# A change to a kernel

A Trainium2 kernel in raw Bass. Each change is traced through the code before it is run; then its result is given, and at the end why.

## The inputs

From the reference program:

~~~python
D_MODEL = 2048
BATCH = 1
SEQ = 1024
DEPTH = 2
DEC_BATCH = 8
DEC_SEQ = 1
PAST_LEN = 8192
PAGE_SIZE = 128
N_A_LAYERS = DEPTH // 2
N_B_LAYERS = DEPTH - N_A_LAYERS
LRU_WIDTH = D_MODEL
LRU_BLOCKS = 8
LRU_BLOCK_W = LRU_WIDTH // LRU_BLOCKS
CONV_W = 4
LRU_C = 8.0
HEAD_DIM = 64
N_Q_HEADS = D_MODEL // HEAD_DIM
N_KV_HEADS = 8
GROUP = N_Q_HEADS // N_KV_HEADS
ATT_WIDTH = N_Q_HEADS * HEAD_DIM
KV_WIDTH = N_KV_HEADS * HEAD_DIM
WINDOW = 128
BLOCK = WINDOW
N_BUCKETS = 32
MAX_DISTANCE = 128
RMS_EPS = 1e-6
NEG_INF = -1e30
kernel_name = "yoco_rglru_swa_sink_decoder_step"
_drawn_inputs = setup_inputs
def setup_inputs(seed: int = 0) -> dict:
    key = jax.random.key(seed)
    ks = jax.random.split(key, 32)
    def nrm(k, shape, scale):
        return jax.random.normal(k, shape, jnp.float32) * scale
    win_rows = min(WINDOW, PAST_LEN)
    u = jax.random.uniform(ks[10], (N_A_LAYERS, LRU_WIDTH), jnp.float32, 0.9, 0.999)
    s = u ** (1.0 / LRU_C)
    a_lambda = jnp.log(s) - jnp.log1p(-s)
    return {
        "x_prompt": nrm(ks[0], (BATCH, SEQ, D_MODEL), 1.0),
        "x_sample": nrm(ks[1], (DEC_BATCH, DEC_SEQ, D_MODEL), 1.0),
        "state_conv": nrm(ks[2], (N_A_LAYERS, DEC_BATCH, CONV_W - 1, LRU_WIDTH), 1.0),
        "state_h": nrm(ks[3], (N_A_LAYERS, DEC_BATCH, LRU_WIDTH), 0.5),
        "cache_k": nrm(ks[4], (DEC_BATCH, win_rows, N_KV_HEADS, HEAD_DIM), 1.0),
        "cache_v": nrm(ks[5], (DEC_BATCH, win_rows, N_KV_HEADS, HEAD_DIM), 1.0),
        "a_norm_pre": 1.0 + nrm(ks[6], (N_A_LAYERS, D_MODEL), 0.05),
        "a_norm_post": 1.0 + nrm(ks[7], (N_A_LAYERS, D_MODEL), 0.05),
        "a_w_in": nrm(ks[8], (N_A_LAYERS, D_MODEL, 2 * LRU_WIDTH), D_MODEL ** -0.5),
        "a_conv_w": nrm(ks[9], (N_A_LAYERS, CONV_W, LRU_WIDTH), CONV_W ** -0.5),
        "a_conv_b": nrm(ks[11], (N_A_LAYERS, LRU_WIDTH), 0.02),
        "a_w_r": nrm(ks[12], (N_A_LAYERS, LRU_BLOCKS, LRU_BLOCK_W, LRU_BLOCK_W), LRU_BLOCK_W ** -0.5),
        "a_b_r": nrm(ks[13], (N_A_LAYERS, LRU_WIDTH), 0.02),
        "a_w_i": nrm(ks[14], (N_A_LAYERS, LRU_BLOCKS, LRU_BLOCK_W, LRU_BLOCK_W), LRU_BLOCK_W ** -0.5),
        "a_b_i": nrm(ks[15], (N_A_LAYERS, LRU_WIDTH), 0.02),
        "a_lambda": a_lambda,
        "a_w_out": nrm(ks[16], (N_A_LAYERS, LRU_WIDTH, D_MODEL), LRU_WIDTH ** -0.5),
        "kv_norm": 1.0 + nrm(ks[17], (D_MODEL,), 0.05),
        "w_kv": nrm(ks[18], (D_MODEL, 2 * KV_WIDTH), D_MODEL ** -0.5),
        "b_norm_pre": 1.0 + nrm(ks[19], (N_B_LAYERS, D_MODEL), 0.05),
        "b_norm_post": 1.0 + nrm(ks[20], (N_B_LAYERS, D_MODEL), 0.05),
        "b_w_qg": nrm(ks[21], (N_B_LAYERS, D_MODEL, 2 * ATT_WIDTH), D_MODEL ** -0.5),
        "b_sinks": nrm(ks[22], (N_B_LAYERS, N_Q_HEADS), 1.0),
        "b_w_out": nrm(ks[23], (N_B_LAYERS, ATT_WIDTH, D_MODEL), ATT_WIDTH ** -0.5),
        "rel_bias_table": nrm(ks[24], (N_BUCKETS, N_Q_HEADS), 0.5),
    }
def setup_inputs(seed=0):
    import zlib
    import numpy as np
    out = dict(_drawn_inputs(seed))
    spreads = {}
    factors = {'a_b_r': 8.0, 'a_b_i': 7.35, 'b_sinks': 7.483}
    for name, (base, spread) in spreads.items():
        noise = np.random.default_rng([zlib.crc32(name.encode()), seed]).standard_normal(out[name].shape)
        drawn = base * np.exp(spread * noise) if base else spread * noise
        out[name] = __import__('jax').numpy.asarray(drawn.astype(out[name].dtype))
    for name, factor in factors.items():
        out[name] = (out[name] * factor).astype(out[name].dtype)
    return out
~~~

## The kernel

This version passes the check below. Parts that the changes do not touch are left out, as marked.

~~~python
from contextlib import ExitStack
import concourse.bass as bass
import concourse.mybir as mybir
import numpy as np
F32 = mybir.dt.float32
F32R = mybir.dt.float32r
ALU = mybir.AluOpType
ACT = mybir.ActivationFunctionType
AXX = mybir.AxisListType.X
P = 128
D = 2048
SEQ = 1024
# ... lines 13 to 19 left out
BLK = 128
NBLK = SEQ // BLK
# ... lines 22 to 30 left out
BW = 3 * BLK
# ... lines 32 to 39 left out
def bucket_one_hot():
# ... lines 41 to 47 left out
    for j in range(BLK, 2 * BLK):
        row[b[2 * BLK - 1 - j], j] = 1.0
# ... lines 50 to 55 left out
def program(nc, t, ctx):
    def sb(name, shape, dt=F32, where=ctx):
        return where.enter_context(nc.sbuf_tensor(name, shape, dt))
# ... lines 59 to 67 left out
    bias_blk = dram("bias_blk", (NH, BLK, 2 * BLK))
# ... lines 69 to 102 left out
    sxs = sb("sxs", [P, 2, 16], where=z)
    spt = sb("spt", [P, 4, KT], where=z)
    z.close()
    z = ExitStack()
    u = sb("u", [P, 4 + NT], where=z)
    cv = sb("cv", [P, 2, NT], where=z)
    gs = sb("gs", [P, NT], where=z)
    h = sb("h", [P, 2, NT], where=z)
    rc = sb("rc", [P, 2, NT], where=z)
    g1 = u[:, 3:3 + NT]
    csp = sb("csp", [P, 2, 2, 2, TG], F32R, where=z)
    z.close()
    z = ExitStack()
    acc = sb("acc", [P, NT], where=z)
    stg = sb("stg", [P, 4, 2, NT], where=z)
    rows = sb("rows", [NOC, D], where=z)
    z.close()
    z = ExitStack()
    k1 = sb("k1", [P, NT], where=z)
    vn = sb("vn", [P, NBLK, 2, 2, HD], F32R, where=z)
    q = sb("q", [P, 2, NT], where=z)
    qa = sb("qa", [P, 4 * BLK], F32R, where=z)
    qb = sb("qb", [P, 4 * BLK], F32R, where=z)
    gb = sb("gb", [P, NT], where=z)
    bb = sb("bb", [P, 2, 2, 2 * BLK], where=z)
    pp = sb("pp", [P, 2, 2, 2 * BLK], where=z)
    pt = sb("pt", [P, 2, 2 * BLK], F32R, where=z)
    ptl = sb("ptl", [P, 2, 2 * BLK], F32R, where=z)
    kvo = sb("kvo", [P, 2, P], where=z)
    ol = sb("ol", [P, 2 * BLK], where=z)
    mx = sb("mx", [P, 6, 2], where=z)
    qz = sb("qz", [P, NB * 72], where=z)
    sbias = sb("sbias", [HD, P], where=z)
    sx = sb("sx", [HD, 6], where=z)
    z.close()
    fin = stg[:, 2:4].rearrange("p a b n -> p (a b n)")
    kcv = k1[:, 0:SEQ].rearrange("p (b n) -> p b n", n=P)
    kst = raw[:, 0:2].rearrange("p a b c -> p (a b) c")
    sp_, spT = kvo[0:HD, 0, :], kvo[:, 1, 0:HD]
    qzd = qz[:].rearrange("p (b s) -> p b s", s=72)
    ps = ctx.enter_context(nc.psum_tensor("ps", [P, 8, 512], F32))
    SETS = (0, 3)
    OC_BANKS = (2, 5, 6, 7)
    FIRST = [(c, kq) for pair in ((0, 1), (2,), (3,)) for c in ((1, 0, 2) if pair == (3,) else (0, 2, 1)) for kq in pair]
    FIRST_BANK = (0, 3, 6)
    FIRST_DONE = [max(n for n, (c, _) in enumerate(FIRST) if c == m) + 1 for m in range(3)]
    X0, X1 = 6, 7
    S = {n: sem(n) for n in (
        "held const_in par_in tab_in x_in0 x_in1 x_in2 x_in3 x_turned par_mm par_turned x_squared x_squared2 w_gain0 x_hi x_lo w_gain x_sum xt_out "
        "dve_step act_step bias_mm bias_sb bias_out blk_out root_in root_done diag diag_mm rstd_ready tab_ready raw0 "
# ... lines 153 to 159 stand in the diff
    RAW = [S[f"raw{i}"] for i in range(NQ)]
    G1_SLOTS = (2, 3, 2, 3)
    CREDIT = NQ
    Q_O1 = 16 * A_ITERS
    Q_O1B = Q_O1 + 64
    Q_B = Q_O1B + 64
    Q_O2 = Q_B + 160
    Q_O2B = Q_O2 + 64
    RAW_O1B = [n * A_ITERS + KT for n in (4, 4, 5, 5)]
    RAW_O2B = [n + KT + 10 * B_ITERS + KT for n in RAW_O1B]
    Q_END = Q_O2B + 64
    C_O1, C_B, C_O2 = Q_O1 // NQ, Q_B // NQ, Q_O2 // NQ
    W_O1 = A_SPLITS * A_ITERS
    W_O1B = W_O1 + 64
    W_B = W_O1B + 64
    W_O2 = W_B + 160
    W_O2B = W_O2 + 64
    RA, RB = 640, NT - 640
    HALF = RA // 2
    HEAD, TAIL = ((0, HALF), (HALF, HALF)), ((RA, RB),)
    A_COLS = tuple((g * TG, TG) for g in range(GROUPS))
    B_COLS = HEAD + TAIL
    X1_AT = [3 + n * 11 // KT for n in range(KT)]
    FIN_AT = [4 + n * 11 // KT for n in range(KT)]
    def grp(g):
        return slice(g * TG, (g + 1) * TG)
    def hold(eng, s, v):
        eng.wait_ge(s, v)
        eng.sem_inc(S["held"], 1)
    def chunk_done(eng, c):
        eng.wait_ge(S["w_used"], c * NQ + NQ + CREDIT)
    class Chain:
        def __init__(self, eng, s, base=0, per=0, i=0):
            self.eng, self.s, self.base, self.per, self.i, self.n = eng, s, base, per, i, 0
        def step(self, op):
            op.then_inc(self.s, 1)
            self.n += 1
        def wait(self):
            self.eng.wait_ge(self.s, self.i * self.per + (self.base + self.n))
        def link(self, op):
            self.step(op)
            self.wait()
        def end(self, iters=1):
            assert not self.per or self.n == self.per, self.n
            return self.base + (self.per * iters if self.per else self.n)
    w_in = t["a_w_in"][0].rearrange("(k p) n -> p k n", p=P)
    w_r = t["a_w_r"][0].rearrange("n (k p) c -> n p k c", p=P)
    w_i = t["a_w_i"][0].rearrange("n (k p) c -> n p k c", p=P)
    w_oa = t["a_w_out"][0].rearrange("(k p) n -> p k n", p=P)
    w_kv = t["w_kv"].rearrange("(k p) n -> p k n", p=P)
# ... lines 210 to 212 left out
    ATT_AT = [3, 4, 6, 8]
    Q_CHUNK, G_CHUNK = [2, 3, 5, 7], [4, 6, 8, 9]
    NBC = len(B_CHUNKS)
    block = ctx.enter_context(nc.Block())
    @block.sync
    def _(sp):
# ... lines 219 to 237 left out
        sp.dma_start(t["sample_conv"][0, :, 0:2, :], t["state_conv"][0, :, 1:3, :]).then_inc(S["state_out"], 16)
# ... lines 239 to 292 left out
        def group(i, first):
            for c, (what, j) in enumerate(B_CHUNKS):
# ... lines 295 to 298 left out
                if c == 5:
                    if not first:
                        sp.wait_ge(S["smp_dve"], i * 3 - 2)
                    for r0, n, j0 in ((1, P - 1, BLK), (0, 1, 2 * BLK - 1)):
# ... lines 303 to 337 left out
        sp.wait_ge(S["state_out"], 16 * 5)
# ... lines 339 to 345 left out
    def _(pool):
        pool.sem_inc(S["w_split"], CREDIT)
        pool.memset(ones[:], 1.0).then_inc(S["ones_ready"], 1)
        def split(slot, loads, free, count, gain, k0, also=None, gained=None, scaled=None):
# ... lines 350 to 356 left out
            hi, lo, w = wsp[:, slot, 0], wsp[:, slot, 1], raw[:, slot]
            if gain is None:
                pool.tensor_copy(hi, w).then_inc(S["w_hi"], 1)
                hold(pool, S["w_hi"], count)
                pool.tensor_tensor(lo, w, hi.bitcast(F32), ALU.subtract).then_inc(S["w_split"], 1)
# ... lines 362 to 370 left out
            pool.tensor_tensor(lo, w, hi.bitcast(F32), ALU.subtract).then_inc(S["w_split"], 1)
# ... lines 372 to 378 left out
        def block_splits(i, first):
            n = i * A_SPLITS
            for c in range(3):
                for j in range(NQ):
                    if first and c == 0:
                        first_gain(j)
                        hi, lo, w = wsp[:, j, 0], wsp[:, j, 1], raw[:, j]
                        pool.tensor_copy(hi, w).then_inc(S["w_hi"], 1)
                        hold(pool, S["w_hi"], j + 1)
                        pool.tensor_tensor(lo, w, hi.bitcast(F32), ALU.subtract).then_inc(S["w_split"], 1)
# ... lines 389 to 415 left out
        def group(i, chunks):
            for c in chunks:
                for j in range(NQ):
                    n = i * 40 + (c * NQ + j + 1)
                    hold(pool, RAW[j], (i * NBC + (c + 1 + loads[j])) * 16)
                    hi, lo, w = wsp[:, j, 0], wsp[:, j, 1], wland[:, j]
# ... lines 422 to 430 left out
                    pool.tensor_tensor(lo, w, hi.bitcast(F32), ALU.subtract).then_inc(S["w_split"], 1)
# ... lines 432 to 440 left out
    def _(pe):
# ... lines 442 to 481 left out
        def gemm(c, w0, which, ready, parts=None, slots=range(NQ), order=range(NQ),
# ... lines 483 to 489 left out
            for j in range(NQ):
# ... lines 491 to 494 left out
                if j == 0 and scored is not None:
# ... lines 496 to 498 left out
                    hold(pe, S["s_read"], scored)
# ... lines 500 to 589 left out
        out_chunk(3 + C_O1, 3 * NQ + W_O1, 1, HEAD)
        pe.wait_ge(S["oc_ready"], 1)
        pe.wait_ge(S["psum_read"], C_O1 + 5)
        for k in range(KT):
            op = pe.transpose(ps[0:NOC, OC_BANKS[k // 4], (k % 4) * P:(k % 4 + 1) * P], ocols[:, k, :], ident[:])
        op.then_inc(S["oc_turned"], 1)
        with pe.Fori(2, O_ITERS) as i:
            for m in range(2):
                out_chunk(i * 2 + m + C_O1, i * 8 + m * NQ + W_O1, m, HEAD)
        for m in range(KT):
            out_chunk(m + KT + C_O1, m * NQ + W_O1B, m % 2, TAIL)
            if m == 0:
                pe.wait_ge(S["oc_sb"], 1)
                range_sum(1, HEAD, X0)
            if m == KT - 2:
                range_sum(2, HEAD, X0)
        def opening():
            def products(j, groups):
                for k in range(QK):
                    for n, (wh, xh) in enumerate(((0, 0), (0, 1), (1, 0))):
                        for g in groups:
                            at, w = B_COLS[g]
                            op = pe.matmul(ps[:, g, 0:w], wsp[:, j, wh, k, :], xsp[:, j * QK + k, xh, at:at + w],
                                           start=(j == 0 and k == 0 and n == 0), stop=(j == NQ - 1 and k == QK - 1 and n == 2))
                return op
            pe.wait_ge(S["psum_read"], C_B + 1)
            pe.wait_ge(S["x1_lo"], KT)
            for j in range(NQ):
                pe.wait_ge(S["w_split"], W_B + j + 1 + CREDIT)
                products(j, (0, 1))
                if j == 0:
                    range_sum(3, TAIL, 3)
            for j in range(NQ):
                for k in range(j * QK, j * QK + QK):
                    pe.wait_ge(S["x1_sq"], KT + k + 1)
                    pe.matmul(ps[:, X1, 0:RB], ones[:], stg[:, k // 2 % 2, k % 2, 0:RB], start=(k == 0), stop=(k == KT - 1))\
                        .then_inc(S["x1_sum"], 1)
                pe.wait_ge(S["x1_lo"], KT + j * QK + QK)
                products(j, (2,)).then_inc(S["w_used"], 1)
        def scores(i, j, b, bank):
            n = i * 32 + j * NBLK + b
            pe.wait_ge(S["s_read"], n + 1)
            if b % 2 == 0:
                pe.wait_ge(S["q_lo"], i * 16 + (j * 4 + b // 2 + 1))
            if b == 0 and j in (0, 2):
                pe.wait_ge(S["ke_lo"], i * 2 + (j // 2 + 1))
            lo, ring = max(b - 1, 0) * BLK, slice(b % 4 * BLK, b % 4 * BLK + BLK)
            for hf, queries in enumerate((qa, qb)):
                for n, ke in enumerate((keh, kel)):
                    op = pe.matmul(ps[:, bank + hf, (BLK if b == 0 else 0):2 * BLK], queries[:, ring], ke[:, lo:(b + 1) * BLK],
                                   start=(n == 0), stop=(n == 1))
# ... lines 641 to 647 stand in the diff
                pe.wait_ge(S["v_lo"], i + 1)
            for hf in range(2):
                for kt in range(1 if b == 0 else 0, 2):
                    op = pe.transpose(ps[:, X0, (hf * 2 + kt) * P:(hf * 2 + kt + 1) * P],
                                      pp[:, b % 2, hf, kt * P:(kt + 1) * P], ident[:])
            op.then_inc(S["p_turned"], 1)
        def mix(i, j, b):
            n = i * 32 + j * NBLK + b
            pe.wait_ge(S["pt_lo"], n + 2)
            pe.wait_ge(S["o_read"], n + 1)
            first = 1 if b == 0 else 0
            for kt in range(first, 2):
                v = vn[:, b - 1 + kt, j // 2].rearrange("p v d -> p (v d)")
                for part, p in enumerate((pt[:, :, :], ptl[:, :, :])):
                    op = pe.matmul(ps[:, X1, 0:2 * BLK], v, p[:, :, kt * P:(kt + 1) * P],
                                   start=(kt == first and part == 0), stop=(kt == 1 and part == 1))
            op.then_inc(S["o_done"], 1)
        def turn_kv(i):
            pe.wait_ge(S["psum_read"], i * NBC + C_B + 4)
            pe.wait_ge(S["pt_lo"], i * 32 + 1)
            pe.wait_ge(S["o_read"], i * 32 + 1)
            for b in range(NBLK):
                op = pe.transpose(ps[:, X0 + b // 4, (b % 4) * P:(b % 4 + 1) * P], gb[:, b * BLK:(b + 1) * BLK], ident[:])
            pe.transpose(ps[0:NB, 3, 0:P], gb[:, SEQ:NT], ident[:])
            pe.transpose(ps[:, 3, P:2 * P], k1[:, SEQ - BLK:SEQ], ident[:])
            op = pe.transpose(ps[0:NB, 3, 2 * P:3 * P], k1[:, SEQ:NT], ident[:])
            op.then_inc(S["v_turned"], 1)
        def sample_turn(i):
            pe.wait_ge(S["o_read"], i * 32 + 33)
            pe.wait_ge(S["pt_lo"], i * 32 + 33)
            pe.wait_ge(S["smp_k_in"], i * 32 + 32)
            for b in range(NB):
                op = pe.transpose(ps[:, X0 + b // 4, (b % 4) * P:(b % 4 + 1) * P], kcv[:, b, :], ident[:])
            op.then_inc(S["smp_pe"], 1)
        def sample_scores(i):
            pe.wait_ge(S["smp_q"], i * 4 + 4)
            pe.wait_ge(S["smp_act"], i * 4 + 2)
            for b in range(NB):
                op = pe.matmul(ps[0:HD, X0, 0:P], qz[:, b * HD:(b + 1) * HD], kst[:, b, :], start=(b == 0), stop=(b == NB - 1))
            op.then_inc(S["smp_pe"], 1)
        def sample_probs(i):
            hold(pe, S["smp_dve"], i * 3 + 2)
            pe.transpose(ps[:, X0, P:P + HD], sp_, ident[0:HD, 0:HD]).then_inc(S["smp_pe"], 1)
        def sample_mix(i):
            pe.wait_ge(S["smp_act"], i * 4 + 4)
            pe.wait_ge(S["smp_v_in"], i * 32 + 32)
            for b in range(NB):
                op = pe.matmul(ps[:, X1, b * NB:(b + 1) * NB], kcv[:, b, :], spT[:, b * NB:(b + 1) * NB], start=True, stop=True)
            op.then_inc(S["smp_pe"], 1)
        def body(i, first):
            parts = [{} for _ in range(NBC)]
            def at(slot, f):
                parts[slot // 8].setdefault(slot % 8, []).append(f)
# ... lines 701 to 704 left out
            for j, c in enumerate(ATT_AT):
                for b in range(NBLK):
                    at(c * 8 + b + 3, lambda j=j, b=b: mix(i, j, b))
            for j, c in enumerate(ATT_AT):
                for b in range(NBLK):
                    at(c * 8 + b + 2, lambda j=j, b=b: turn(i, j, b))
            for j, c in enumerate(ATT_AT):
                bank = SETS[(c + 1) % 2]
                for b in range(NBLK):
                    at(c * 8 + b, lambda j=j, b=b, bank=bank: scores(i, j, b, bank))
            for c in range(NBC):
# ... lines 716 to 719 left out
                if c - 1 in ATT_AT:
                    scored = i * 32 + ATT_AT.index(c - 1) * NBLK + NBLK + 1
# ... lines 722 to 727 left out
        def final_turn(k, n):
# ... lines 729 to 731 left out
            blocks = RA // BLK if n < KT else NBLK - RA // BLK
            for b in range(blocks):
                op = pe.transpose(ps[:, b0 + b // 4, (b % 4) * P:(b % 4 + 1) * P], slot[:, b * BLK:(b + 1) * BLK], ident[:])
# ... lines 735 to 756 left out
    def _(act):
# ... lines 758 to 762 left out
        act.sem_inc(S["pt_ready"], 1)
# ... lines 764 to 778 left out
        def params_read():
            act.wait_ge(S["par_mm"], 1)
            for n in range(2):
                act.activation(prm[:, n * 8:n * 8 + 8, :].rearrange("p a b -> p (a b)"), ps[:, n, 0:8 * NROW], ACT.Copy)\
                    .then_inc(S["par_turned"], 1)
            act.wait_ge(S["par_turned"], 2)
        def x_high(n):
            w = P if n < 8 else NB
            for j in range(NQ):
                act.wait_ge(S["x_turned"], n * NQ + j + 1)
                act.activation(xsp[:, j * QK:(j + 1) * QK, 0, n * P:n * P + w],
                               ps[:, 4 + j, 0:QK * P].rearrange("p (k c) -> p k c", k=QK)[:, :, 0:w], ACT.Copy)\
# ... lines 791 to 795 left out
        def gain(i, c, j):
# ... lines 797 to 799 left out
            for k in range(QK):
                w = raw[:, slot, k, :]
                op = act.activation(w, w, ACT.Copy, scale=prm[:, j * QK + k, R_GPRE:R_GPRE + 1])
# ... lines 803 to 824 left out
        act.activation(spt[:, 1, :], spt[:, 0, :], ACT.Exp, scale=-1.0).then_inc(S["root_done"], 1)
        act.wait_ge(S["bias_out"], 16)
        act.dma_start(bias_blk[:, :, :], bass.AP(bias_row.tensor, BLK - 1, [[BW, NH], [-1, BLK], [1, 2 * BLK]]))\
            .then_inc(S["blk_out"], 16)
        def conv_hi(i, g):
            act.activation(csp[:, g % 2, 0, :, :], cv[:, :, grp(g)], ACT.Copy).then_inc(S["conv_hi"], 1)
        def gate_tanh(src, n, which, cols=A_COLS):
            for g, (at, w) in enumerate(cols):
                act.wait_ge(S["gs_ready"], n * GROUPS + g + 1)
                act.activation(ps[:, SETS[which] + g, 0:w], src[:, at:at + w], ACT.Tanh, scale=0.5)\
                    .then_inc(S["gt_ready"], 1)
        def restage(loaded, cols, quarters, tiles=QK):
            for kq in quarters:
                act.wait_ge(LAND[kq], loaded)
                for k in range(kq * QK, kq * QK + tiles):
                    act.activation(xsp[:, k, 0, 0:cols], land[:, k, 1, 0:cols], ACT.Copy).then_inc(S["stage_hi"], 1)
        A_STEPS = 12
        def recurrent(i, last):
# ... lines 843 to 857 left out
            for g in range(GROUPS):
                for m in range(2):
# ... lines 860 to 863 left out
                    act.activation(hm, ps[:, X0, 0:TG], ACT.Tanh, bias=hbr[:, bass.ds(k, 1)], scale=0.5).then_inc(S["r_read"], 1)
                    hold(act, S["ri_done"], u0 + 3)
                    act.activation(ps[:, X1, 0:TG], ps[:, X1, 0:TG], ACT.Tanh, bias=hbi[:, bass.ds(k, 1)], scale=0.5)\
                        .then_inc(S["i_turned"], 1)
                    hold(act, S["r_read"], i * 6 + g * 2 + m + 2)
                    own.step(act.activation(rc[:, m, grp(g)], hm, ACT.Exp, bias=nsp4[:, bass.ds(k, 1)], scale=nsp4[:, bass.ds(k, 1)]))
                    hold(act, S["act_step"], i * A_STEPS + own.n)
                    own.step(act.activation(hm, hm, ACT.Tanh, bias=sp2[:, bass.ds(k, 1)], scale=sp2[:, bass.ds(k, 1)]))
# ... lines 872 to 889 left out
            if last:
# ... lines 891 to 893 left out
                for m in range(2):
                    act.wait_ge(S["y_ready"], i * 2 + m + 1)
                    act.activation(xsp[:, KT - 2 + m, 0, :], (gs[:], g1)[m], ACT.Copy).then_inc(S["stage_hi"], 1)
# ... lines 897 to 903 left out
        def split_hi(loads, q0, m, j):
            act.wait_ge(RAW[j], 16 * (loads[j] + m + 1))
            act.wait_ge(S["w_used"], m * NQ + j - NQ + q0 + 1 + CREDIT)
            act.activation(wsp[:, j, 0], raw[:, j], ACT.Copy).then_inc(S["w_hi2"], 1)
        def out_read(c_base, done, c, cols, first=None):
# ... lines 909 to 917 left out
            for g, (at, w) in enumerate(cols):
                act.activation(stg[:, slot, 0, at:at + w], ps[:, bank + g, 0:w], ACT.Copy)
# ... lines 920 to 924 left out
        def first_pass(c_base, done, lo):
            with act.Fori(lo, O_ITERS - 1) as i:
                for m in range(2):
# ... lines 928 to 931 left out
                    for g, (at, w) in enumerate(HEAD):
                        act.activation(stg[:, m, 0, at:at + w], ps[:, SETS[m] + g, 0:w], ACT.Copy)
# ... lines 934 to 947 left out
        def x1_tile(k, n):
# ... lines 949 to 951 left out
            act.activation(xsp[:, k, 0, at:at + w], x1, ACT.Copy).then_inc(S["x1_hi"], 1)
# ... lines 953 to 964 left out
        act.wait_ge(S["oc_turned"], 1)
        for n in range(4):
            op = act.activation(rows[:, n * 512:(n + 1) * 512], ps[0:NOC, OC_BANKS[n], :], ACT.Copy)
        op.then_inc(S["oc_sb"], 1)
        act.wait_ge(S["oc_sb"], 1)
        act.dma_start(t["prompt_conv"][0, 0], rows[0:3, :]).then_inc(S["state_out"], 16)
        act.dma_start(t["sample_conv"][0, :, 2, :], rows[3:11, :]).then_inc(S["state_out"], 16)
        act.dma_start(t["prompt_h"][0], rows[11:12, :]).then_inc(S["state_out"], 16)
        act.dma_start(t["sample_h"][0], rows[12:20, :]).then_inc(S["state_out"], 16)
# ... lines 974 to 994 left out
                head_loads(m + 1, 0, x_t)
        roots(6, [ps[:, 3, 0:RB]])
        for k in range(KT):
            x1_tile(k, k + KT)
        roots(7, [rstd[:, RA:NT]])
        pk = t["prompt_k"].rearrange("a r h d -> (a r) (h d)")
        pv = t["prompt_v"].rearrange("a r h d -> (a r) (h d)")
        sk = t["sample_k"].rearrange("b o h d -> (b o) (h d)")
        sv = t["sample_v"].rearrange("b o h d -> (b o) (h d)")
        def keys_values(i):
            act.wait_ge(S["v_turned"], i + 1)
            act.wait_ge(S["kv_out"], i * 64 + 64)
            for n in range(2):
                act.activation(vn[:, n * 4:n * 4 + 4, :, 0, :], ps[:, X0 + n, :].rearrange("p (b e d) -> p b e d", e=2, d=HD), ACT.Copy)
            act.activation(kvo[:, 0, :], ps[:, X1, 3 * P:4 * P], ACT.Copy).then_inc(S["v_hi"], 1)
            act.activation(ol[HD:HD + NB, 0:P], ps[0:NB, 3, 0:P], ACT.Copy)
            act.activation(kvo[:, 1, :], ps[:, 3, P:2 * P], ACT.Copy)
            act.activation(ol[HD:HD + NB, P:2 * P], ps[0:NB, 3, 2 * P:3 * P], ACT.Copy).then_inc(S["kv_ready"], 1)
            act.wait_ge(S["kv_ready"], i + 1)
            col = bass.ds(i * P, P)
            act.dma_start(pk[:, col], kvo[:, 1, :]).then_inc(S["kv_out"], 16)
            act.dma_start(pv[:, col], kvo[:, 0, :]).then_inc(S["kv_out"], 16)
            act.dma_start(sk[:, col], ol[HD:HD + NB, P:2 * P]).then_inc(S["kv_out"], 16)
            act.dma_start(sv[:, col], ol[HD:HD + NB, 0:P]).then_inc(S["kv_out"], 16)
        def key_high(i, e):
            if e == 0:
                act.wait_ge(S["psum_read"], i * NBC + C_B + 3)
                act.wait_ge(S["w_split"], W_B + NQ + CREDIT)
            else:
                hold(act, S["s_done"], i * 32 + 16)
            for half in range(2):
                op = act.activation(keh[half * HD:half * HD + HD, :], k1[e * HD:e * HD + HD, 0:SEQ], ACT.Copy)
            op.then_inc(S["ke_hi"], 1)
        def query_high(i, j, p):
            cols, ring = slice(p * 256, p * 256 + 256), slice(p % 2 * 256, p % 2 * 256 + 256)
            scored = i * 32 + j * NBLK + 2 * p - 2
            if p == 0:
                act.wait_ge(S["q_head"], i * 4 + (j + 1))
            if p == 1:
                act.wait_ge(S["psum_read"], i * NBC + Q_CHUNK[j] + C_B + 3)
            if scored > 0:
                act.wait_ge(S["s_done"], scored)
            act.activation(qa[0:HD, ring], q[0:HD, j % 2, cols], ACT.Copy)
            act.activation(qb[HD:P, ring], q[HD:P, j % 2, cols], ACT.Copy).then_inc(S["q_hi"], 1)
        def exps(i, j, b):
            n = i * 32 + j * NBLK + b
            lo = BLK if b == 0 else 0
            act.wait_ge(S["negm"], n + 1)
            act.activation(mx[:, 3, :], mx[:, 2, :], ACT.Exp)
            for hf in range(2):
# ... lines 1045 to 1050 stand in the diff
            if b == 0:
                act.activation(pt[:, :, BLK:2 * BLK], ps[:, X0, :].rearrange("p (h c) -> p h c", h=2)[:, :, BLK:2 * BLK], ACT.Copy)\
                    .then_inc(S["pt_ready"], 1)
            else:
                act.activation(pt[:, :, :].rearrange("p h c -> p (h c)"), ps[:, X0, :], ACT.Copy).then_inc(S["pt_ready"], 1)
        def output_low(i, j, b):
            act.wait_ge(S["o_done"], i * 32 + j * NBLK + b + 1)
            act.activation(ol[0:HD, :], ps[HD:P, X1, 0:2 * BLK], ACT.Copy).then_inc(S["o_low"], 1)
        def store_y(i, j):
            act.wait_ge(S["y_ready"], i * 4 + j + 1 + 2 * A_ITERS)
            act.dma_start(y_t[bass.ds(i * 4 + j, 1), :, 0:SEQ].rearrange("o p n -> (o p) n"), q[:, j % 2, 0:SEQ])\
                .then_inc(S[f"yb_out{j % 2}"], 16)
        ck = t["cache_k"].rearrange("b r h d -> r b (h d)")
        cv_ = t["cache_v"].rearrange("b r h d -> r b (h d)")
        skn = t["sample_k"].rearrange("b o h d -> o b (h d)")
        svn = t["sample_v"].rearrange("b o h d -> o b (h d)")
        def sample_keys(i):
            act.wait_ge(S["s_read"], i * 32 + 33)
            act.dma_start(kcv, ck[:, :, bass.ds(i * P, P)]).then_inc(S["smp_k_in"], 16)
        def sample_new_key(i):
            act.wait_ge(S["smp_k_in"], i * 32 + 16)
            act.wait_ge(S["kv_out"], i * 64 + 128)
            act.dma_start(kcv[0:1, :, :], skn[:, :, bass.ds(i * P, P)]).then_inc(S["smp_k_in"], 16)
        def sample_turned(i):
            act.wait_ge(S["smp_pe"], i * 4 + 1)
            act.dma_start(kcv, cv_[:, :, bass.ds(i * P, P)]).then_inc(S["smp_v_in"], 16)
            for n in range(2):
                act.activation(kst[:, n * 4:n * 4 + 4, :].rearrange("p a b -> p (a b)"), ps[:, X0 + n, :], ACT.Copy)\
                    .then_inc(S["smp_act"], 1)
        def sample_new_value(i):
            act.wait_ge(S["smp_v_in"], i * 32 + 16)
            act.dma_start(kcv[0:1, :, :], svn[:, :, bass.ds(i * P, P)]).then_inc(S["smp_v_in"], 16)
        def sample_exp(i):
            act.wait_ge(S["smp_dve"], i * 3 + 1)
            act.activation(sx[:, 3:4], sx[:, 2:3], ACT.Exp)
            act.activation(sp_, sp_, ACT.Exp, bias=sx[:, 1:2], accum_out=sx[:, 4:5]).then_inc(S["smp_act"], 1)
        def sample_probs(i):
            act.wait_ge(S["smp_pe"], i * 4 + 3)
            act.activation(spT, ps[:, X0, P:P + HD], ACT.Copy).then_inc(S["smp_act"], 1)
        def attention(i, last):
            todo = [(9, 0, lambda: key_high(i, 0)), (16, 0, lambda: keys_values(i)), (41, 0, lambda: key_high(i, 1))]
            for j in range(4):
                for p in range(4):
                    todo.append((ATT_AT[j] * 8 + max(p * 2 - 2, 0), 1.5 + 0.1 * p if p else 0.2, lambda j=j, p=p: query_high(i, j, p)))
            todo += [(72, 0, lambda: sample_keys(i)), (73, 1, lambda: sample_new_key(i)), (75, 1, lambda: sample_turned(i)),
                     (77, 0.5, lambda: sample_new_value(i)), (77, 1, lambda: sample_exp(i)), (79, 1, lambda: sample_probs(i))]
            for j in range(4):
                at = ATT_AT[j] * 8
                for b in range(NBLK):
# ... lines 1100 to 1105 stand in the diff
                    todo.append((g * 8 + 12, 0, lambda j=j: store_y(i, j)))
            if last:
                for kq, at in enumerate((79.5, 81, 83)):
                    todo.append((at, 4, lambda kq=kq: restage(128, SEQ, (kq,))))
                todo.append((85, 4, lambda: restage(128, SEQ, (3,), 2)))
                todo.append((85, 5, lambda: last_tiles(i)))
            for _, _, f in sorted(todo, key=lambda x: x[:2]):
                f()
        def last_tiles(i):
            act.wait_ge(S["w_used"], Q_O2 + CREDIT)
            for j in (2, 3):
                act.wait_ge(S["y_ready"], i * 4 + j + 1 + 2 * A_ITERS)
                act.activation(xsp[:, i * 4 + j, 0, 0:SEQ], q[:, j % 2, 0:SEQ], ACT.Copy).then_inc(S["stage_hi"], 1)
        for i in range(B_ITERS):
            attention(i, i == B_ITERS - 1)
        yp = t["y_prompt"][0].rearrange("(b p) (k c) -> k p b c", p=P, c=P)
        def final_out(k, n):
            b0, s = SETS[n % 2] + 1, n % 2
            b_lo, b_hi = (0, RA // BLK) if n < KT else (RA // BLK, NBLK)
            w = (b_hi - b_lo) * BLK
            yn = stg[:, s, 0, 0:w]
            act.wait_ge(S["fin_turned"], n + 1)
            act.wait_ge(S[f"fin_out{s}"], 16 * (n // 2) + 16)
            act.activation(yn[:, 0:min(w, 512)], ps[:, b0, 0:min(w, 512)], ACT.Copy)
            if n < KT:
                op = act.activation(yn[:, 512:w], ps[:, b0 + 1, 0:w - 512], ACT.Copy)
            else:
                op = act.activation(rows[0:NB, k * P:(k + 1) * P], ps[0:NB, b0 + 1, 0:P], ACT.Copy)
            op.then_inc(S["fin_sb"], 1)
            act.wait_ge(S["fin_sb"], n + 3)
            act.dma_start(yp[k, :, b_lo:b_hi, :], yn.rearrange("p (b c) -> p b c", c=P)).then_inc(S[f"fin_out{s}"], 16)
        for n, c in enumerate((1, 0, 2)):
            out_read(C_O2, 2 * KT, n, HEAD, first=c)
        out_read(C_O2, 2 * KT, 3, HEAD)
        first_pass(C_O2, 2 * KT, 2)
        out_read(C_O2, 2 * KT, KT - 2, HEAD)
        act.activation(warm[:, 2:3], ident[:, 0:1], ACT.Sqrt)
        for j in range(NQ):
            split_hi(RAW_O2B, Q_O2B, 0, j)
        out_read(C_O2, 2 * KT, KT - 1, HEAD)
        for n in range(4):
            act.wait_ge(S[f"x1_out{n}"], 144)
        head_loads(0, 2 * KT, x1_t)
        for m in range(KT):
            if m < KT - 1:
                for j in range(NQ):
                    split_hi(RAW_O2B, Q_O2B, m + 1, j)
            out_read(C_O2, 2 * KT, m + KT, TAIL)
            if m == 0:
                roots(8, [rstd[:, at:at + w] for at, w in HEAD])
# ... lines 1156 to 1165 left out
    def _(dve):
        own = Chain(dve, S["dve_step"])
        for n, v in (("psum_read", 2), ("o_sq", 2), ("s_read", 1),
                     ("o_read", 1), ("i_read", 1)):
# ... lines 1170 to 1239 left out
        def evac(c, dst, which, scale=None, head=None, last=None, cols=A_COLS):
            chunk_done(dve, c)
            for g, (at, w) in enumerate(cols):
                src = ps[:, SETS[which] + g, 0:w]
                if scale is None:
                    op = dve.tensor_tensor(dst[:, at:at + w], src, rstd[:, at:at + w], ALU.mult)
                else:
                    op = dve.scalar_tensor_tensor(out=dst[:, at:at + w], in0=src, scalar=scale, in1=rstd[:, at:at + w],
# ... lines 1248 to 1262 left out
        def restage(before, cols, quarters, tiles=QK):
# ... lines 1264 to 1268 left out
        def recurrent(i, last):
# ... lines 1270 to 1325 left out
            for m in range(2):
# ... lines 1327 to 1332 left out
                dve.tensor_copy(oc[:, 11:20], h[:, m, SEQ - 1:NT]).then_inc(S["oc_ready"], 1)
# ... lines 1334 to 1409 left out
            add_squares(C_O1, 0, m + KT, m % 2, TAIL)
            if m == 0:
                own.link(inverse_root((S["norm_mm"], 1), 2, [(ps[:, X0 + g, 0:HALF], ps[:, X0 + g, 0:HALF]) for g in range(2)]))
                for s in range(2):
                    dve.wait_ge(S[f"o_out{s}"], 16 * O_ITERS + 16)
            if m == KT - 2:
                inverse_root((S["norm_mm"], 2), 4, [(rstd[:, at:at + w], ps[:, X0 + g, 0:w]) for g, (at, w) in enumerate(HEAD)])\
                    .then_inc(S["rstd_ready"], 1)
            for k in range(KT):
                if X1_AT[k] == m + 1:
                    x1_tile(k, k)
                    if k:
                        x1_low(k - 1, k - 1)
            if m == X1_AT[KT - 1] - 1:
                x1_low(KT - 1, KT - 1)
                dve.wait_ge(S["x1_acc"], KT)
                dve.sem_inc(S["acc_ready"], 1)
        dve.wait_ge(S["o_sq"], 2 * KT + 2)
        dve.sem_inc(S["acc_ready"], 1)
        own.link(inverse_root((S["norm_mm"], 3), 6, [(ps[:, 3, 0:RB], ps[:, 3, 0:RB])]))
        for k in range(KT):
            x1_tile(k, k + KT)
            if k:
                x1_low(k - 1, k - 1 + KT)
        x1_low(KT - 1, 2 * KT - 1)
        inverse_root((S["x1_sum"], KT), 7, [(rstd[:, RA:NT], ps[:, X1, 0:RB])]).then_inc(S["rstd_ready"], 1)
        dve.wait_ge(S["rstd_ready"], 3)
        for s in range(4):
            dve.wait_ge(S[f"x1_out{s}"], 144)
        dve.sem_inc(S["b_used"], 2)
        def softmax_in(i, j, b, own):
            n = i * 32 + j * NBLK + b
            lo = BLK if b == 0 else 0
            bank = SETS[(ATT_AT[j] + 1) % 2]
            if b == 0:
                hold(dve, S[f"b_in{j % 2}"], i * 32 + 16 * (j // 2) + 16)
            hold(dve, S["s_done"], n + 1)
            for hf in range(2):
                op = dve.tensor_tensor_reduce(pp[:, b % 2, hf, lo:2 * BLK], ps[:, bank + hf, lo:2 * BLK],
                                              bb[:, j % 2, hf, lo:2 * BLK], 1.0, NEG, ALU.add, ALU.max, mx[:, 0, hf:hf + 1])
            op.then_inc(S["s_read"], 1)
            dve.wait_ge(S["s_read"], n + 2)
            sk = nsk[:, bass.ds(i * 8 + j * 2, 2)]
            own.link(dve.scalar_tensor_tensor(out=mx[:, 1, :], in0=mx[:, 0, :], scalar=-1.0, in1=sk, op0=ALU.mult, op1=ALU.min))
            dve.tensor_tensor(mx[:, 2, :], mx[:, 1, :], sk, ALU.subtract).then_inc(S["negm"], 1)
            if b == NBLK - 1:
                dve.sem_inc(S["b_used"], 1)
        def softmax_out(i, j, b, own):
            n = i * 32 + j * NBLK + b
            lo = BLK if b == 0 else 0
# ... lines 1460 to 1469 stand in the diff
            for hf in range(2):
                op = dve.tensor_tensor(q[hf * HD:hf * HD + HD, j % 2, b * BLK:(b + 1) * BLK],
                                       ps[0:HD, X1, hf * BLK:(hf + 1) * BLK], ol[0:HD, hf * BLK:(hf + 1) * BLK], ALU.add)
            op.then_inc(S["o_read"], 1)
        def probs_lo(i, j, b):
            dve.wait_ge(S["pt_ready"], i * 32 + j * NBLK + b + 2)
            lo = BLK if b == 0 else 0
            dve.tensor_tensor(ptl[:, :, lo:2 * BLK], ps[:, X0, :].rearrange("p (h c) -> p h c", h=2)[:, :, lo:2 * BLK],
                              pt[:, :, lo:2 * BLK].bitcast(F32), ALU.subtract).then_inc(S["pt_lo"], 1)
        def values_lo(i):
            dve.wait_ge(S["v_hi"], i + 1)
            for n in range(2):
                v = vn[:, n * 4:n * 4 + 4]
                op = dve.tensor_tensor(v[:, :, :, 1, :], ps[:, X0 + n, :].rearrange("p (b e d) -> p b e d", e=2, d=HD),
                                       v[:, :, :, 0, :].bitcast(F32), ALU.subtract)
            op.then_inc(S["v_lo"], 1)
        def key_low(i, e):
            dve.wait_ge(S["ke_hi"], i * 2 + (e + 1))
            rows_e = slice(e * HD, e * HD + HD)
            for half in range(2):
                op = dve.tensor_tensor(kel[half * HD:half * HD + HD, :], k1[rows_e, 0:SEQ], keh[rows_e, :].bitcast(F32), ALU.subtract)
            op.then_inc(S["ke_lo"], 1)
        def query_low(i, j, p):
            cols, ring = slice(p * 256, p * 256 + 256), slice(p % 2 * 256, p % 2 * 256 + 256)
            dve.wait_ge(S["q_hi"], i * 16 + (j * 4 + p + 1))
            dve.tensor_tensor(qa[HD:P, ring], q[0:HD, j % 2, cols], qa[0:HD, ring].bitcast(F32), ALU.subtract)
            dve.tensor_tensor(qb[0:HD, ring], q[HD:P, j % 2, cols], qb[HD:P, ring].bitcast(F32), ALU.subtract).then_inc(S["q_lo"], 1)
        def chunk_out(i, c):
            what, j = B_CHUNKS[c]
            cc = i * NBC + c + C_B
            if what == "k":
                evac(cc, k1, c % 2, last=S["psum_read"], cols=B_COLS)
            elif what == "v":
                evac(cc, gb, c % 2, last=S["psum_read"], cols=B_COLS)
            elif what == "q":
                dve.wait_ge(S[f"yb_out{j % 2}"], i * 32 + 16 * (j // 2) + 16)
                evac(cc, q[:, j % 2, :], c % 2, scale=0.125, head=S["q_head"], last=S["psum_read"], cols=B_COLS)
                dve.wait_ge(S["psum_read"], cc + 3)
                query_low(i, j, 0)
                rows_e = slice((j // 2) * HD, (j // 2 + 1) * HD)
                for hf in range(2):
                    col = j * 2 + hf
                    op = dve.tensor_copy(qzd[rows_e, :, col:col + 1].rearrange("p b o -> p (b o)"), q[hf * HD:hf * HD + HD, j % 2, SEQ:NT])
                op.then_inc(S["smp_q"], 1)
            else:
                evac(cc, gb, c % 2, cols=B_COLS)
        def gate_out(i, c, step, own):
            j = B_CHUNKS[c][1]
            if step == 0:
                silu(i * 4 + j + 2 * A_ITERS, gb, c % 2, B_COLS)
            else:
                dve.wait_ge(S["psum_read"], i * NBC + c + C_B + 3)
                own.step(dve.tensor_copy(gsm[:, bass.ds(i * 4 + j, 1), :].rearrange("p o n -> p (o n)"), gb[:, SEQ:NT]))
                dve.wait_ge(S["o_read"], i * 32 + j * NBLK + NBLK + 1)
# ... lines 1524 to 1539 left out
        def sample_out(i):
            dve.wait_ge(S["smp_pe"], i * 4 + 4)
            for e in range(2):
                for hf in range(2):
                    op = dve.tensor_copy(qs[hf * HD:hf * HD + HD, bass.ds(i * 4 + 2 * e, 2), 0, :],
                                         ps[e * HD:e * HD + HD, X1, 0:HD].rearrange("p (b e j v) -> p e v j b", e=2, j=2, v=2)[:, e, hf])
# ... lines 1546 to 1548 left out
        def attention(i, own, last):
            todo = [(c * 8 + 9, 1.4, lambda c=c: chunk_out(i, c)) if c in G_CHUNK and c in ATT_AT else (c * 8 + 8, 0, lambda c=c: chunk_out(i, c)) for c in range(NBC)]
            todo.append((2 * 8 + 3, 0, lambda: values_lo(i)))
            todo += [(10, 0, lambda: key_low(i, 0)), (42, 0, lambda: key_low(i, 1))]
            todo += [(ATT_AT[j] * 8 + max(p * 2 - 2, 0), 4, lambda j=j, p=p: query_low(i, j, p)) for j in range(4) for p in (1, 2, 3)]
            todo += [(77, 5, lambda: sample_max(i, own)), (78, 5, lambda: sample_scale(i, own)), (82, 5, lambda: sample_out(i))]
            for c in G_CHUNK:
                late = 1 if c in ATT_AT else 0
                todo.append((c * 8 + 9 + late, 1.5, lambda c=c: gate_out(i, c, 0, own)))
                todo.append((c * 8 + 10 + late, 1.5, lambda c=c: gate_out(i, c, 1, own)))
            for j in range(4):
                at = ATT_AT[j] * 8
                for b in range(NBLK):
                    todo.append((at + b + 4, 1, lambda j=j, b=b: output(i, j, b)))
                    todo.append((at + b + 1, 2, lambda j=j, b=b: softmax_out(i, j, b, own)))
                    todo.append((at + b + 2, 2.5, lambda j=j, b=b: probs_lo(i, j, b)))
                    todo.append((at + b, 3, lambda j=j, b=b: softmax_in(i, j, b, own)))
            if last:
                todo.append((78.5, 5, lambda: sample_gate(slice(0, 12), own)))
                for kq, at in enumerate((79.5, 82, 83)):
                    todo.append((at, 6, lambda kq=kq: y_stage(kq, own)))
                todo.append((82, 5.5, lambda: sample_gate(slice(12, 16), own)))
                todo.append((85, 6, lambda: y_stage(3, own)))
            for _, _, f in sorted(todo, key=lambda x: x[:2]):
# ... lines 1573 to 1620 left out
_OUTS = [("y_prompt", (1, SEQ, D)), ("y_sample", (NB, 1, D)), ("prompt_conv", (1, 1, 3, D)), ("prompt_h", (1, 1, D)),
         ("prompt_k", (1, BLK, NKV, HD)), ("prompt_v", (1, BLK, NKV, HD)), ("sample_conv", (1, NB, 3, D)),
# ... lines 1623 to 1637 left out
~~~

## The check

Each version is built for the chip and then run in the instruction-level simulator with its race detector on. The run must end, and the outputs must be finite and agree with the reference within bounds. A version can fail by a data race, a semaphore race, a deadlock, NaN or inf, wrong values, a read of memory that it has not written, or a refusal by the build. The simulator fills memory that was never written with NaN and refuses most reads of bytes that still belong to an earlier tile.

## Change 1, to the kernel above

~~~diff
--- before.py
+++ after.py
@@ -153,7 +153,7 @@
         "raw1 raw2 raw3 w_gained w_hi w_split w_used psum_read ri_done r_read i_read i_turned cv_ready conv_hi conv_lo "
         "gs_ready gt_ready w_ready root y_ready y_out0 y_out1 o_sq o_out0 o_out1 acc_ready norm_mm land_in0 land_in1 "
         "land_in2 land_in3 stage_hi stage_used x1_ready x1_scaled x1_back x1_sum x1_sq x1_out0 x1_out1 x1_out2 x1_out3 "
-        "oc_ready oc_turned oc_sb state_out s_done s_read negm p_exp p_ready p_turned pt_ready o_done o_read b_in0 "
+        "oc_ready oc_turned oc_sb state_out s_done s_read negm p_exp p_ready p_ready2 p_turned pt_ready o_done o_read b_in0 "
         "b_in1 v_turned v_hi v_lo kv_ready pt_lo o_low kv_out yb_out0 yb_out1 fin_ready fin_turned fin_sb fin_out0 "
         "fin_out1 ys_out smp_k_in smp_v_in smp_b_in smp_q smp_pe smp_act smp_dve ones_ready b_used w_hi2 x1_hi x1_lo x1_acc ke_hi ke_lo q_head q_hi q_lo").split()}
     LAND = [S[f"land_in{i}"] for i in range(NQ)]
@@ -641,7 +641,7 @@
             op.then_inc(S["s_done"], 1)
         def turn(i, j, b):
             n = i * 32 + j * NBLK + b
-            pe.wait_ge(S["p_ready"], n + 1)
+            pe.wait_ge(S["p_ready2"], n + 1)
             pe.wait_ge(S["pt_lo"], n + 1)
             if b == 0 and j == 0:
                 pe.wait_ge(S["kv_ready"], i + 1)
@@ -1045,6 +1045,11 @@
                 s = pp[:, b % 2, hf, lo:2 * BLK]
                 op = act.activation(s, s, ACT.Exp, bias=mx[:, 1, hf:hf + 1], accum_out=mx[:, 4, hf:hf + 1])
             op.then_inc(S["p_exp"], 1)
+        def normal(i, j, b):
+            n = i * 32 + j * NBLK + b
+            act.wait_ge(S["p_ready"], n + 1)
+            s = pp[:, b % 2, 1, (BLK if b == 0 else 0):2 * BLK]
+            act.activation(s, s, ACT.Copy, scale=mx[:, 5, 1:2]).then_inc(S["p_ready2"], 1)
         def turned(i, j, b):
             n = i * 32 + j * NBLK + b
             act.wait_ge(S["p_turned"], n + 1)
@@ -1100,6 +1105,7 @@
                     todo.append((at + b + 3, 0.5, lambda j=j, b=b: output_low(i, j, b)))
                     todo.append((at + b + 2, 1, lambda j=j, b=b: turned(i, j, b)))
                     todo.append((at + b, 2, lambda j=j, b=b: exps(i, j, b)))
+                    todo.append((at + b + 1, 0.1, lambda j=j, b=b: normal(i, j, b)))
                 g = G_CHUNK[j]
                 todo.append((g * 8 + (9.7 if g in ATT_AT else 8), 3, lambda j=j, g=g: gate_tanh(gb, i * 4 + j + 2 * A_ITERS, g % 2, B_COLS)))
                 if not last or j < 2:
@@ -1460,10 +1466,8 @@
             dve.wait_ge(S["p_exp"], n + 1)
             own.link(dve.tensor_tensor(mx[:, 5, :], mx[:, 3, :], mx[:, 4, :], ALU.add))
             own.link(dve.reciprocal(mx[:, 5, :], mx[:, 5, :]))
-            for hf in range(2):
-                s = pp[:, b % 2, hf, lo:2 * BLK]
-                op = dve.tensor_scalar(s, s, mx[:, 5, hf:hf + 1], None, ALU.mult)
-            op.then_inc(S["p_ready"], 1)
+            s = pp[:, b % 2, 0, lo:2 * BLK]
+            dve.tensor_scalar(s, s, mx[:, 5, 0:1], None, ALU.mult).then_inc(S["p_ready"], 1)
         def output(i, j, b):
             n = i * 32 + j * NBLK + b
             dve.wait_ge(S["o_low"], n + 1)
~~~

### Trace

1. Hunks in order.
- Semaphore list: the name `p_ready2` is added.
- `turn` on PE: the wait moves from `p_ready` to `p_ready2`, same value `n + 1`. It guards the transposes of `pp[:, b % 2]` into bank X0.
- New ACT function `normal`: it waits for `p_ready`, scales `pp[:, b % 2, 1, ...]` in place by `mx[:, 5, 1:2]`, and increments `p_ready2`.
- ACT `attention` schedule: one `normal` per (j, b), with key `(at + b + 1, 0.1)`.
- DVE `softmax_out`: the loop over `hf` becomes one `tensor_scalar` on half 0, which increments `p_ready`. Half 1 leaves the DVE.

2. Legality. `act.activation(s, s, ACT.Copy, scale=mx[:, 5, 1:2])` has an fp32 SBUF source and destination and a [128, 1] pointer scale. The Trainium skill's ScalarE page allows scale as a per-partition pointer, and the kernel itself uses Copy with `scale=prm[...]`. `p_ready2` is in the string that builds `S`, so `S["p_ready2"]` exists. The operands are legal.

3. Does PE see both halves? At i=0, j=0, b=0, n=0, DVE finishes half 0 and sets `p_ready` to 1. ACT waits for `p_ready >= 1`, writes half 1 and sets `p_ready2` to 1. PE waits for `p_ready2 >= 1`. Half 0 is covered through DVE, ACT and PE; half 1 is covered directly. For b=3, n=3, each count is 4. Increments and waits match one for one, with one incrementer per semaphore.

4. Is `mx[:, 5, 1]` ready for ACT? DVE forms it with `own.link(dve.reciprocal(...))`, which waits for completion before the `tensor_scalar` that increments `p_ready`. The scale is therefore written before the ACT read. Half 1 of `pp` was written by ACT in `exps`. Its `p_exp` increment was awaited by DVE before `p_ready`, so that same-engine read-after-write is also ordered by semaphores.

5. Can the next `softmax_out` overwrite `mx[:, 5, :]` under ACT's read? `softmax_out(b+1)` starts with a wait on `p_exp >= n + 2`. That increment comes from `exps(b+1)` at key `(at + b + 1, 2)`. `normal(b)` stands before it on ACT at `(at + b + 1, 0.1)`, and the ACT queue is strict FIFO. The overwrite comes after the read.

6. Reuse of `pp[:, b % 2]`: `softmax_in(b+2)` waits for `s_done >= n + 3`, from `scores(b+2)`. In PE slot at+b+2 the functions are added as mix, turn, scores, so `turn(b)` precedes `scores(b+2)`. `turn(b)` itself waited for `p_ready2`. Both the ACT write and the PE read are finished.

7. The new ACT wait can also block ACT, so the orders need merging. The question is whether DVE, before reaching `softmax_out(b)` at `(at + b + 1, 2)`, needs anything that ACT gives only after `(at + b + 1, 0.1)`. A middle trip, j=0, b=3, slot 28: ACT reaches `normal` at (28, 0.1). DVE's items before (28, 2) are `output(0,0)` at (28, 1) and then `softmax_out(0,3)`. `output(0,0)` waits for `o_low`, which ACT gave at (27, 0.5). `softmax_out(0,3)` needs `exps(0,3)` at (27, 2), already issued. This trip flows.

8. First trip, j=0, b=0: `normal` stands at (25, 0.1). DVE's `chunk_out(2)`, the q chunk for j=0, is at (24, 0). It needs `query_high(0,0)` at (24, 0.2), which ACT passes earlier. This trip flows too.

9. Last trip of the head, j=0, b=7: `ATT_AT[0] = 3`, at=24, so `normal(0,7)` has key (32, 0.1). It waits for `p_ready >= 8`, which `softmax_out(0,7)` increments at DVE key (32, 2). What stands before that on DVE in slot 32? `chunk_out(3)`: 3 is not in `G_CHUNK = [4, 6, 8, 9]`, so its key is (3*8+8, 0) = (32, 0). `Q_CHUNK[1] = 3` makes it the q chunk of j=1. After `evac`, that branch runs `query_low(i, j, 0)`, whose first instruction is `dve.wait_ge(S["q_hi"], i * 16 + (j * 4 + p + 1))`, here 5.

10. Who gives the fifth `q_hi`? `query_high` increments once per call. The four calls for j=0 have slots 24, 24, 26 and 28. The fifth is `query_high(1,0)`, with slot `ATT_AT[1]*8 + 0` = 32 and priority `0.2` since p=0. ACT's sorted order in slot 32 is therefore `normal(0,7)` at 0.1, then `query_high(1,0)` at 0.2.

11. This closes a cycle. ACT waits in `normal(0,7)` for `p_ready` 8 and has not issued `query_high(1,0)`. DVE waits in `chunk_out(3)` for `q_hi` 5 and has not reached `softmax_out(0,7)`. Neither sequencer can step over its wait, and the only printed producers of both counts are behind those waits. Before the change, ACT had no wait on `p_ready` at this point, so it reached `query_high` freely. The initial credits on lines 1170 on are left out. The wait formula `i*16 + (j*4+p+1)` equals the exact number of calls, so a credit would let query 0 be read before it is written. The printed form speaks for zero.

12. Do other heads repeat it? j=1, b=7 is at (40, 0.1). `chunk_out(4)` is a gate chunk delayed to (41, 1.4), so nothing blocks there. j=2 ends at (56, 0.1), where `chunk_out(6)` is also delayed to (57, 1.4). j=3 ends at (72, 0.1), where `chunk_out(8)` is delayed to (73, 1.4). Only the adjacent heads 0 and 1, whose attention starts at chunks 3 and 4, form the cycle, and they do so in the first group, i=0.

13. Weighing: the data paths of steps 3 to 6 are ordered, and the values would be the same products as before. The stall of steps 9 to 11 depends on no timing, because it follows from the two fixed program orders. It should be met at i=0, slot 32, before any later output. The forecast is a deadlock between ACT on `p_ready` and DVE on `q_hi`.

Verdict before the run: it deadlocks (chance of passing: 3 in 100).

### Result

The version deadlocked.

~~~text
DeadlockException: Deadlock detected!
simulate(): machine quiescent with 24 timeline(s) still parked — deadlock:
  core 0 I-18116: parked on SemWait { wait: SyncWait { sync_type: semaphore, id: 182, ant_name: Some("p_ready"), wait_mode: sem_ge_imm, wait_value: Some(8), wait_reg: None }, receive_overhead_ns: 8 }
  core 0 I-2066: parked on SemWait { wait: SyncWait { sync_type: semaphore, id: 131, ant_name: Some("raw0"), wait_mode: sem_ge_imm, wait_value: Some(1120), wait_reg: None }, receive_overhead_ns: 8 }
  core 0 I-21744: parked on SemWait { wait: SyncWait { sync_type: semaphore, id: 221, ant_name: Some("q_hi"), wait_mode: sem_ge_imm, wait_value: Some(5), wait_reg: None }, receive_overhead_ns: 7 }
[cut]
~~~

## Trying a fix

Step 11 found this cycle: ACT's `p_ready` wait for 8 in `normal(0,7)` and DVE's `q_hi` wait for 5 in `chunk_out(3)`. `raw0` at 1120 is likely downstream; the message is cut. The repair tried here runs `normal` after slot-mate `query_high`, yet before `exps(b+1)`, preserving step 5.

~~~diff
--- before.py
+++ after.py
@@ -1106,5 +1106,5 @@
                     todo.append((at + b + 2, 1, lambda j=j, b=b: turned(i, j, b)))
                     todo.append((at + b, 2, lambda j=j, b=b: exps(i, j, b)))
-                    todo.append((at + b + 1, 0.1, lambda j=j, b=b: normal(i, j, b)))
+                    todo.append((at + b + 1, 1.9, lambda j=j, b=b: normal(i, j, b)))
                 g = G_CHUNK[j]
                 todo.append((g * 8 + (9.7 if g in ATT_AT else 8), 3, lambda j=j, g=g: gate_tanh(gb, i * 4 + j + 2 * A_ITERS, g % 2, B_COLS)))
~~~

At (32, 1.9) `query_high(1,0)` has already been issued, so DVE passes `chunk_out(3)` and reaches `softmax_out(0,7)`. `exps(b+1)` still follows at priority 2, and its `negm` wait already implied `softmax_out(b)`. `turned(b)` comes a slot later, so PE gets `p_ready2` in time. Counts and memory stay unchanged. The remaining risk is a second fault after slot 32, hidden by the deadlock, perhaps in left-out lines; the printed orders show none. Chance of passing: 90 in 100.

The patched version passed the check.

The pass confirms that both program orders now run to the end with values in bounds; the patched version was not run on a chip. The patch cures the fault: `normal` stays on ACT, and only its place in the queue moves. At 1.9 it also falls behind `output_low`, `turned` and the later `query_high` calls of its slot, which the cycle did not require.

## Why change 1 failed

The deciding rule comes from the code: the sorted lists fix each engine's program order, and a wait blocks everything behind it on that engine. Before the change PE held the wait on `p_ready`, in `turn`, so ACT reached `query_high` freely. The Trainium skill's page on debugging hangs names unsatisfiable semaphore waits as a cause of hangs, so a chip would hang too (not run).

The trace in hindsight. The trace's forecast was right, by the real cause. Steps 9 to 11 decided it, and they hold.

Step 11 could not see whether left-out lines give `q_hi` an initial credit, and argued from the wait formula that they do not. The park on `q_hi` settles that doubt, since the four calls for head 0 alone did not meet it. The pass of the patched version bears out steps 3 to 6: the data paths were ordered, and only the place of `normal` was at fault.

To carry over. When a cross-engine wait is inserted into a list sorted by keys, merge both engines' orders over every slot, the head boundaries included. Check that nothing the other engine needs first, such as the next head's `query_high`, stands behind the new wait.
